# A change to a kernel

A Trainium2 kernel in raw Bass. Each change is traced through the code before it is run; then its result is given, and at the end why.

## The inputs

From the reference program:

~~~python
D_MODEL = 1024
BATCH = 1
SEQ = 1024
DEPTH = 2
GRID_W = 64
HEAD_DIM = 64
N_BRANCH = 4
BRANCH_W = 256
Q_BLOCK = 128
ROPE_THETA = 10000.0
EPS = 1e-6
NEG_INF = -1e30
MLA_HEADS = 4
MLA_Q_LORA = 256
MLA_KV_LORA = 128
MLA_NOPE = 64
MLA_ROPE = 32
MLA_V = 64
GQA_HEADS = 4
GQA_KV_HEADS = 2
DIL_PATTERNS = ((128, 1), (512, 4), (2048, 16))
DIL_GROUPS = 3
DIL_HEADS = 4
WIN_HEADS = 4
WIN_KV_HEADS = 2
WIN_HALF = 128
WIN_BLOCK = 128
T5_BUCKETS = 32
T5_MAX_DIST = 1024
T5_HEADS = DIL_GROUPS * DIL_HEADS + WIN_HEADS
IN_WIDTHS = (
    MLA_Q_LORA, MLA_KV_LORA, MLA_ROPE,
    GQA_HEADS * HEAD_DIM, GQA_KV_HEADS * HEAD_DIM, GQA_KV_HEADS * HEAD_DIM,
    DIL_GROUPS * DIL_HEADS * HEAD_DIM, DIL_GROUPS * DIL_HEADS * HEAD_DIM, DIL_GROUPS * DIL_HEADS * HEAD_DIM,
    WIN_HEADS * HEAD_DIM, WIN_KV_HEADS * HEAD_DIM, WIN_KV_HEADS * HEAD_DIM,
    N_BRANCH * BRANCH_W,
    N_BRANCH * D_MODEL,
)
IN_WIDTH = sum(IN_WIDTHS)
_drawn_inputs = setup_inputs
def setup_inputs(seed: int = 0) -> dict:
    key = jax.random.key(seed)
    ks = jax.random.split(key, 16)
    f32 = jnp.float32
    def nrm(k, shape, scale):
        return jax.random.normal(k, shape, f32) * scale
    def gain(k, shape):
        return 1.0 + 0.05 * jax.random.normal(k, shape, f32)
    return {
        "x": nrm(ks[0], (BATCH, SEQ, D_MODEL), 1.0),
        "norm_g": gain(ks[1], (DEPTH, D_MODEL)),
        "w_in": nrm(ks[2], (DEPTH, D_MODEL, IN_WIDTH), D_MODEL ** -0.5),
        "mla_q_norm_g": gain(ks[3], (DEPTH, MLA_Q_LORA)),
        "mla_kv_norm_g": gain(ks[4], (DEPTH, MLA_KV_LORA)),
        "w_mla_q_up": nrm(ks[5], (DEPTH, MLA_Q_LORA, MLA_HEADS * (MLA_NOPE + MLA_ROPE)), MLA_Q_LORA ** -0.5),
        "w_mla_kv_up": nrm(ks[6], (DEPTH, MLA_KV_LORA, MLA_HEADS * (MLA_NOPE + MLA_V)), MLA_KV_LORA ** -0.5),
        "gqa_q_norm_g": gain(ks[7], (DEPTH, HEAD_DIM)),
        "gqa_k_norm_g": gain(ks[8], (DEPTH, HEAD_DIM)),
        "win_sink": nrm(ks[9], (DEPTH, WIN_HEADS), 0.5),
        "t5_table": nrm(ks[10], (T5_BUCKETS, T5_HEADS), 0.2),
        "w_branch": nrm(ks[11], (DEPTH, N_BRANCH, BRANCH_W, D_MODEL), BRANCH_W ** -0.5),
        "w_out": nrm(ks[12], (DEPTH, D_MODEL, D_MODEL), D_MODEL ** -0.5),
        "final_norm_g": gain(ks[13], (D_MODEL,)),
    }
def setup_inputs(seed=0):
    import zlib
    import numpy as np
    out = dict(_drawn_inputs(seed))
    spreads = {}
    factors = {'norm_g': 6.371,
     'mla_q_norm_g': 8.0,
     'mla_kv_norm_g': 8.0,
     'gqa_q_norm_g': 8.0,
     'gqa_k_norm_g': 8.0,
     'win_sink': 8.0,
     't5_table': 4.069}
    for name, (base, spread) in spreads.items():
        noise = np.random.default_rng([zlib.crc32(name.encode()), seed]).standard_normal(out[name].shape)
        drawn = base * np.exp(spread * noise) if base else spread * noise
        out[name] = jnp.asarray(drawn.astype(out[name].dtype))
    for name, factor in factors.items():
        out[name] = (out[name] * factor).astype(out[name].dtype)
    return out
~~~

## The kernel

This version passes the check below. Parts that the changes do not touch are left out, as marked.

~~~python
from contextlib import ExitStack
import numpy as np
import concourse.bass as bass
from concourse import mybir
F32 = mybir.dt.float32
F32R = mybir.dt.float32r
ALU = mybir.AluOpType
ACT = mybir.ActivationFunctionType
AX = mybir.AxisListType
P = 128
S = 1024
D = 1024
DEPTH = 2
ST = S // P
KC = D // P
HALF = 512
NB = 4
BW = 256
BC = BW // P
HD = 64
HEADS = 4
# ... lines 22 to 58 left out
    for kind, ((half, dilation), stride) in enumerate(zip(PATTERNS + ((WIN, 1),), STRIDES + (1,))):
# ... lines 60 to 79 left out
class Counts:
    def __init__(self):
        self.total = {}
    def inc(self, ins, sem, n=1):
        ins.then_inc(sem, n)
        self.total[sem] = self.total.get(sem, 0) + n
class Chain:
    def __init__(self, eng, sem, counts):
        self.eng, self.sem, self.counts, self.n = eng, sem, counts, 0
    def add(self, ins):
# ... lines 90 to 93 left out
def build(nc, x, norm_g, w_in, q_norm_g, kv_norm_g, w_q_up, w_kv_up, gqa_q_g, gqa_k_g, win_sink,
          t5_table, w_branch, w_out, final_g, c_onehot, c_mask, c_rope_a, c_rope_b, c_ident,
          out):
    with ExitStack() as ctx:
        def sb(name, shape, dt=F32):
            return ctx.enter_context(nc.sbuf_tensor(name, shape, dt))
        def lent(name, shape):
            with nc.sbuf_tensor(name, shape, F32R) as t:
                return t
        def sem(name):
            return ctx.enter_context(nc.semaphore(name))
        ctx.enter_context(nc.allow_non_contiguous_dma(reason="gains of one layer, by channel"))
        xres = nc.dram_tensor("xres", [S, D], F32, kind="Internal").ap()
        toep = nc.dram_tensor("toep", [T5_HEADS, P * TOEP], F32, kind="Internal").ap()
        dil_out = nc.dram_tensor("dil_out", [GROUPS, S, BC * 2 * REC], F32, kind="Internal").ap()
        xh = sb("xh", [P, KC, S], F32R)
        xl = sb("xl", [P, KC, S], F32R)
        acc = sb("acc", [P, KC * S])
        acc_x = acc[:, :].rearrange("p (t d) -> p t d", t=ST)
# ... lines 113 to 118 stand in the diff
        pt_hi = yh[:, :, :].rearrange("p c s -> p (c s)").rearrange("p (j n) -> p j n", n=2 * P)
        pt_lo = yl[:, :, :].rearrange("p c s -> p (c s)").rearrange("p (j n) -> p j n", n=2 * P)
        gs = sb("gs", [P, BC, S])
        wraw = sb("wraw", [P, 2, WSLOT, P])
        wh = sb("wh", [P, 2, WSLOT, P], F32R)
# ... lines 124 to 130 stand in the diff
        bv = att[:, 3 * S:4 * S].rearrange("p (t c) -> p t c", t=ST)
        cqT = [gs[:, 0, :], att[:, 0:S]]
        ckT = [gs[:, 1, :], att[:, S:2 * S]]
        cv = [a.rearrange("p (t c) -> p t c", c=P) for a in (rows_buf[:, :], att[:, 2 * S:2 * S + 12 * P])]
# ... lines 135 to 146 stand in the diff
        sig_mid = wup[:, 0:2 * HALF].rearrange("p (b n) -> p b n", b=2)
        b_last = rows_buf[:, 0:6 * HD]
        yn = rows_buf[:, 6 * HD:6 * HD + 2 * BW].rearrange("p (b c) -> p b c", b=2)
        rope_a = sb("rope_a", [P, ST, 2, ROPE])
        rope_b = sb("rope_b", [P, ST, 2, HD])
        ident = sb("ident", [P, P])
        fold = sb("fold", [P, HD])
        gcol = sb("gcol", [P, KC + 3])
        gqg = sb("gqg", [P, 2, HD])
        nsink = sb("nsink", [P, HEADS])
# ... lines 157 to 186 left out
        a_sin = prob_flat[:, 1888:2048].rearrange("p (h c) -> p h c", h=5)
        a_kn = pt_flat[:, 0:768].rearrange("p (b h c) -> p b h c", b=2, h=4)
        bias_flat = biasb[:, :, :].rearrange("p h c -> p (h c)")
        b_w = 6 * HD
        b_rows = [prob_flat[:, t * b_w:(t + 1) * b_w] for t in range(5)] + [
            pt_flat[:, t * b_w:(t + 1) * b_w] for t in range(2)] + [b_last]
        b_out = bias_flat[:, 0:2 * b_w].rearrange("p (b c) -> p b c", b=2)
        b_cos = bias_flat[:, 2 * b_w:3 * b_w]
        b_sin = bias_flat[:, 3 * b_w:4 * b_w]
        yc = prob[:, :, :].rearrange("p b (t c) -> p b t c", t=4)
        d_min = pt_flat[:, 0:16].rearrange("p (t h) -> p t h", t=4)
        d_rec = pt_flat[:, 16:32].rearrange("p (t h) -> p t h", t=4)
        d_arg, d_exp = pt_flat[:, 32:80], pt_flat[:, 80:128]
# ... lines 200 to 202 left out
        xg = att[:, 0:2 * S].rearrange("p (b k t) -> p b k t", b=2, k=KC)
        sig = gs[:, :, :].rearrange("p c s -> p (c s)").rearrange("p (b n) -> p b n", b=4)
        fin_g = att[:, 0:D]
        fin_x = att[:, D:3 * D].rearrange("p (b n) -> p b n", b=2)
        squares = att[:, 2 * S:4 * S].rearrange("p (b n) -> p b n", b=2)
        ps = ctx.enter_context(nc.psum_tensor("ps", [P, 8, HALF], F32))
# ... lines 209 to 248 left out
        t_ready = sem("t_ready")
        t_freed_dve = sem("t_freed_dve")
        t_freed_act = sem("t_freed_act")
        up_ready = sem("up_ready")
# ... lines 253 to 258 stand in the diff
        pv_done = sem("pv_done")
        v_rest = sem("v_rest")
# ... lines 261 to 263 left out
        o_freed_dve = sem("o_freed_dve")
# ... lines 265 to 282 left out
        pool_chain = sem("pool_chain")
        layer_sems = raw_in + x_in + dil_stored + bias_in + [
# ... lines 285 to 291 stand in the diff
        late_sems = [out_ready, out_added, x_sq, var_set, rstd_set, dve_chain, act_chain, pool_chain]
        out_stored = sem("out_stored")
# ... lines 294 to 303 left out
        tgroups = []
        t_counts = {"dve": 0, "act": 0}
        def tgroup(who):
            t_counts[who] += 1
            tgroups.append((who, t_counts[who]))
            return len(tgroups) - 1
        def wait_tbank(eng, g):
            if g >= 2:
                who, n = tgroups[g - 2]
                eng.wait_ge(t_freed_dve if who == "dve" else t_freed_act, n)
        units = []
        o_counts = {"dve": 0, "act": 0}
        def unit(q, k, bias, chunks, who, **more):
            s = len(units)
            w = 2 if bias is None else 1
            ring, size = (2, S) if bias is None else (4, HALF if "sink" in more else 2 * P)
            u = dict(q=q, k=k, bias=bias, chunks=chunks, who=who, groups=[], ring=ring, nk=k.shape[1],
                     logits=ps[:, s % 2 * w:(s % 2 + 1) * w, :].rearrange("p b n -> p (b n)"),
                     prob=prob_flat[:, s % ring * size:(s % ring + 1) * size], **more)
            u["o"] = ps[:, 6 + s % 2, 0:HD]
            if bias is None:
                u["product"] = ps[:, 6 + s // 2 % 2, 0:2 * P]
                u["o"] = ps[:, 6 + s // 2 % 2, (s % 2 + 4) * HD:(s % 2 + 5) * HD]
            o_counts[who] += 1
            u["o_count"] = o_counts[who]
            units.append(u)
            return len(units) - 1
        def plain_chunks(v):
            return [(P, P * j, v(j)) for j in range(ST)]
        branches = []
        for n in range(NB):
# ... lines 335 to 344 left out
            if n == 0:
                t = []
                u0 = len(units)
                for st, h, e in ((a, b, c) for a in range(0, ST, 2) for b in range(HEADS) for c in range(2)):
                    unit(aqT[0:QA, h, (st + e) * P:(st + e + 1) * P], akT[0:QA, h, :], None,
                         plain_chunks(lambda j: va[:, j, h, :]), "dve", st=st + e, head=h)
                b["passes"].append(dict(tiles=t, units=(u0, len(units))))
            elif n == 1:
                t = []
                u0 = len(units)
# ... lines 355 to 363 stand in the diff
                    L = S // r
                    table_g = bias_mid if g == 1 else biasb
                    for hp in range(2):
                        t = [tile([(C_OFF + w * C_W + g * BW + hp * P, P, 0)]) for w in (2, 0, 1)]
# ... lines 368 to 395 left out
            else:
# ... lines 397 to 400 left out
                for st in range(ST):
                    lo, hi = max(0, st - 1), min(ST, st + 2)
                    for h in range(HEADS):
                        kv = h // 2
# ... lines 405 to 452 left out
                if y_by_tile and u0 <= s - ly < u1 and units[s - ly]["head"] == HEADS - 1:
                    y.append(tgroup("dve"))
            return y
        def dense_steps(b):
            u0, u1 = b["span"]
            tiles_at_once = 2 if b["n"] == 0 else 1
            for s in range(u0, u1 + 5):
# ... lines 460 to 464 left out
                last = (i - 4) // 4
# ... lines 466 to 474 left out
        for b in branches:
            n = b["n"]
            if n == 0:
                b["prep"] = {}
                for s in range(ST + 3):
                    if s < ST:
                        b["prep"]["cq", s] = tgroup("dve")
                    if 0 <= s - 3:
                        b["prep"]["q", s - 3] = tgroup("act")
                        b["prep"]["k", s - 3] = tgroup("act")
# ... lines 485 to 488 left out
            for v in b["passes"][0]["v_groups"]:
                v[0] = tgroup("act")
            b["y"] = plan_dense(b) if n < 2 else plan_units(*b["span"], n != 2, b["passes"] if n == 2 else ())
# ... lines 492 to 498 stand in the diff
        fill_bank, fill_freed_at = [], []
        tile_used_at = {}
        merges = toks = silus = copies = 0
        for b in branches:
# ... lines 503 to 505 left out
            for p in steps:
                tt = b["gate_tiles"] if p is b else p["tiles"]
                p["gate_fill" if p is b else "fill"] = len(fill_bank)
# ... lines 509 to 545 left out
        def _(sp):
# ... lines 547 to 551 left out
            sp.dma_start(ident[:, :], c_ident).then_inc(tables_in, 16)
# ... lines 553 to 559 left out
            with sp.Fori(0, DEPTH) as l:
# ... lines 561 to 613 left out
                sp.wait_ge(exp_done, c_u0)
                load_bias(0)
                load_bias(1)
                for i, p in enumerate(dil_passes):
                    if i == 4:
                        sp.wait_ge(exp_done, dil_passes[2]["units"][0])
# ... lines 620 to 628 left out
                sp.wait_ge(exp_done, c_u1)
# ... lines 630 to 650 left out
        def _(pe):
# ... lines 652 to 662 left out
            with pe.Fori(0, DEPTH) as l:
                inc = counts.inc
                def split_product(dst, n, lhs, rhs, ks):
                    last = None
                    for i, k in enumerate(ks):
# ... lines 668 to 670 left out
                        last = pe.matmul(dst, al, bh, start=False, stop=i == len(ks) - 1)
                    return last
                def by_channel(dst, t, half, ks=range(KC), act=None):
                    toks = slice(half * HALF, (half + 1) * HALF)
# ... lines 675 to 690 left out
                def one_product(dst, t, half, m, ks=range(KC), act=None):
                    i, form = divmod(m, 3)
                    k = ks[i]
                    toks = slice(half * HALF, (half + 1) * HALF)
# ... lines 695 to 718 left out
                def wait_operands(p):
                    pe.wait_ge(t_freed_act, tgroups[p["v_groups"][-1][0]][1])
# ... lines 721 to 739 left out
                def tok_step(t, kk, st, bank, w):
                    toks = slice(st * P, (st + 1) * P)
                    dst = ps[:, bank, 0:w]
                    for k in range(2):
                        ah, al = xh[:, 2 * kk + k, toks], xl[:, 2 * kk + k, toks]
                        bh, bl = wh2[:, t % 2, k, 0:w], wl2[:, t % 2, k, 0:w]
                        first, last = kk == 0 and k == 0, kk == 3 and k == 1
# ... lines 747 to 761 left out
                for st in range(ST):
# ... lines 763 to 771 left out
                    for k in range(KC):
                        ins = pe.transpose(ps[:, 2 * (st % 2) + k // 4, (k % 4) * P:(k % 4 + 1) * P],
                                           prob[:, st % 2, k * P:(k + 1) * P], ident[:, :])
                    inc(ins, xt_ready)
                pg = 0
                def logits(s):
# ... lines 778 to 784 stand in the diff
                    for g, chunks in units[s]["groups"]:
                        wait_tbank(pe, g)
                        for i, (m, c0, _) in enumerate(chunks):
                            ins = pe.transpose(ps[0:m, 4 + g % 2, i * P:(i + 1) * P],
                                               units[s]["prob"][:, c0:c0 + m], ident[:, :])
                        inc(ins, t_ready)
                def values(s, u0):
                    nonlocal pg
                    u = units[s]
                    if s - 2 >= u0:
                        v = units[s - 2]
                        pe.wait_ge(o_freed_dve if v["who"] == "dve" else o_freed_act, v["o_count"])
                    n, total = 0, len(u["chunks"])
                    for g, chunks in u["groups"]:
                        who, count = tgroups[g]
                        pe.wait_ge(t_freed_dve if who == "dve" else t_freed_act, count)
# ... lines 801 to 810 left out
                def dense_attention(b):
                    y = iter(b["y"])
                    for s, begins, transposed, product, folded, tiles in dense_steps(b):
                        if begins:
                            if s - 2 >= b["span"][0]:
                                pe.wait_ge(exp_done, s - 1)
                            logits(s)
                        for st in tiles:
                            v = [u for u in units[:s - 4] if u["st"] == st][-1]
                            pe.wait_ge(o_freed_dve, v["o_count"])
                            y_transposes(next(y), yn[:, st % 2, :])
                        if product is not None:
                            u = units[product]
                            if product - 4 >= b["span"][0]:
                                pe.wait_ge(o_freed_dve, units[product - 4]["o_count"])
                            pe.wait_ge(t_freed_dve, tgroups[u["groups"][-1][0]][1])
# ... lines 827 to 838 left out
                        if not begins and s - b["span"][1] < 4:
                            i = s - b["span"][1]
                            pe.wait_ge(exp_done, s if i == 0 else b["span"][1])
                            if b["n"] == 0:
                                pe.wait_ge(w_split, branches[1]["tok_tiles"][0] + 1)
# ... lines 844 to 846 left out
                    for v in units[b["span"][1] - 2:b["span"][1]]:
                        pe.wait_ge(o_freed_dve, v["o_count"])
# ... lines 849 to 859 left out
                for b in branches:
# ... lines 861 to 900 left out
                    if n == 0:
                        pe.wait_ge(upw_in, 32)
                        for s in range(ST + 3):
                            fills_part(b["gate_fill"], b["gate_tiles"], PREP_PART * s, PREP_PART * (s + 1))
                            if s < ST:
                                g = b["prep"]["cq", s]
                                pe.wait_ge(cq_set, s + 1)
# ... lines 908 to 912 left out
                            if 0 <= s - 1 < ST:
                                i = s - 1
                                pe.wait_ge(t_freed_dve, tgroups[b["prep"]["cq", i]][1])
                                if i >= 1:
                                    pe.wait_ge(up_freed, i)
# ... lines 918 to 923 left out
                            if 0 <= s - 3:
                                i = s - 3
                                pe.wait_ge(rope_set, i + 1)
                                for what, src in (("q", a_qn), ("k", a_kn)):
                                    g = b["prep"][what, i]
                                    wait_tbank(pe, g)
                                    for h in range(HEADS):
                                        ins = pe.transpose(ps[0:QA, 4 + g % 2, h * P:(h + 1) * P],
                                                           src[:, i % 2, h, :], ident[:, :])
                                    inc(ins, t_ready)
# ... lines 934 to 941 stand in the diff
                        if n == 3:
                            pe.wait_ge(yl_set, 2 * 3)
# ... lines 944 to 948 left out
                    if n >= 2:
                        for s in range(u0, u1 + ly):
                            k, i = divmod(s - u0, 16)
                            if s < u1:
                                if n == 2 and k and i == 0:
                                    wait_operands(b["passes"][k])
                                if s - 2 >= u0:
                                    pe.wait_ge(nm_set, s - 1)
# ... lines 957 to 971 left out
                            if n == 3 and 0 <= s - u1 < 2:
                                pe.wait_ge(nm_set, u1)
                                merge_gate_ahead(b, s - u1)
                            if n != 2 and u0 <= s - ly < u1 and units[s - ly]["head"] == HEADS - 1:
                                v = units[s - ly]
                                pe.wait_ge(o_freed_dve, v["o_count"])
                                y_transposes(next(y), yn[:, v["st"] % 2, :])
                        for v in units[u1 - 2:u1]:
                            pe.wait_ge(o_freed_dve if v["who"] == "dve" else o_freed_act, v["o_count"])
                    if n == 2:
                        pe.wait_ge(nm_set, u1)
# ... lines 983 to 986 left out
                    pe.wait_ge(exp_done, b["passes"][-1]["units"][1])
                    last_y = b["y"][-1]
                    pe.wait_ge(t_freed_dve, tgroups[last_y][1])
                    pe.wait_ge(t_freed_act, act_groups_before(last_y))
# ... lines 991 to 994 left out
                    for i, t in enumerate(b["merge_tiles"]):
                        pe.wait_ge(w_split, t + 1)
                        for half in range(2):
# ... lines 998 to 1004 left out
                                pe.wait_ge(yl_set, 2 * n + half + 1)
                            if merged % 16 >= 2:
# ... lines 1007 to 1021 stand in the diff
                            pe.wait_ge(mg_done, merged + (st - 3 if st < 4 else st - 7))
                        if c == 0 and st == 0:
# ... lines 1024 to 1027 left out
                for c in range(2):
                    tok_product(out_tiles[4 * c:4 * c + 4], HALF, enter_out(c), out_ready)
# ... lines 1030 to 1033 left out
        def _(act):
            act.wait_ge(consts_in, 16 * 3)
            act.activation(onehot_r, onehot, ACT.Copy).then_inc(onehot_set, 1)
# ... lines 1037 to 1043 left out
            with act.Fori(0, DEPTH) as l:
                inc = counts.inc
                chain = Chain(act, act_chain, counts)
                def empty_group(g, dst, src, scale=1.0):
                    act.wait_ge(t_ready, g + 1)
                    inc(act.activation(dst, src, ACT.Copy, scale=scale), t_freed_act)
# ... lines 1050 to 1059 left out
                def exps(s, u0):
                    u = units[s]
                    act.wait_ge(nm_set, s + 1)
                    dst = u["prob"][:, 0:u["nk"]]
                    if u["bias"] is None:
                        src = u["logits"]
                        if s - 2 >= u0:
                            act.wait_ge(t_ready, units[s - 2]["groups"][-1][0] + 1)
# ... lines 1068 to 1079 left out
                def dilated_out(s):
                    u = units[s]
                    act.wait_ge(pv_done, s + 1)
# ... lines 1083 to 1087 left out
                    act.wait_ge(exp_done, s + 1)
# ... lines 1089 to 1097 left out
                def empty_fill(p, j, n):
# ... lines 1099 to 1104 left out
                    toks = slice(half * HALF, (half + 1) * HALF)
# ... lines 1106 to 1141 left out
                def split_high(n):
                    act.wait_ge(t_freed_dve, tgroups[branches[n]["y"][-1]][1])
                    for half in range(2):
                        toks = slice(half * HALF, (half + 1) * HALF)
                        inc(act.activation(yh[:, :, toks], gs[:, :, toks], ACT.Copy), yh_set)
                merged = 0
                for b in branches:
# ... lines 1149 to 1174 left out
                    if n == 0:
                        for s in range(1, ST + 4):
# ... lines 1177 to 1179 left out
                            if s - 1 < ST:
                                i = s - 1
                                act.wait_ge(up_ready, i + 1)
                                if i >= 2:
                                    act.wait_ge(t_ready, b["prep"]["k", i - 2] + 1)
                                heads = ps[:, 7, :].rearrange("p (h c) -> p h c", h=HEADS)
# ... lines 1186 to 1203 left out
                    if n < 2:
                        for s, begins, transposed, product, _, _ in dense_steps(b):
                            if product is not None:
                                pair = product // 2
                                act.wait_ge(pair_ready, pair + 1)
                                if pair >= 2:
                                    act.wait_ge(pv_done, 2 * pair - 2)
                                inc(act.activation(pair_out[:, pair % 2, :], units[product]["product"], ACT.Copy),
                                    pair_emptied)
                            if transposed is not None:
                                for i, (g, _) in enumerate(units[transposed]["groups"]):
                                    act.wait_ge(t_ready, g + 1)
# ... lines 1216 to 1221 left out
                    if n >= 2:
                        for s in range(u0, u1 + lv):
# ... lines 1224 to 1242 left out
                            if u0 <= s - lt < u1:
                                for g, chunks in units[s - lt]["groups"]:
                                    if tgroups[g][0] == "act":
                                        if pg >= 2:
                                            act.wait_ge(pv_done, pg_unit[pg - 2] + 1)
                                        empty_group(g, ptsb[:, pg % 2, :], ps[:, 4 + g % 2, :])
# ... lines 1249 to 1254 left out
                        merged += 2 * KC
                        continue
                    split_high(n)
# ... lines 1258 to 1266 stand in the diff
                    for i in range(2 * KC):
                        if merged == 8 * KC - 1:
                            act.wait_ge(gates_done, 1)
# ... lines 1270 to 1280 stand in the diff
                    act.wait_ge(out_added, ST + st + 1)
                    if st >= 2:
# ... lines 1283 to 1290 left out
            for st in range(ST):
                if st >= 2:
                    act.wait_ge(fin_done, st - 1)
                act.activation(fin_x[:, st % 2, :], acc_x[:, st, :], ACT.Copy, scale=rstd[:, st:st + 1]).then_inc(fin_scaled, 1)
        @block.vector
        def _(dve):
# ... lines 1297 to 1303 left out
            dve.tensor_tensor(spread_lo, over_columns, spread_hi.bitcast(F32), ALU.subtract).then_inc(table_spread, 1)
            for h in range(T5_HEADS):
# ... lines 1306 to 1309 left out
                dve.tensor_tensor(toep_rows[h % len(toep_rows)], ps[:, h % 2, :], maskrow[:, kind * TOEP:(kind + 1) * TOEP],
                                  ALU.add).then_inc(toep_masked, 1)
            dve.wait_ge(tables_in, 16 * 3)
            dve.tensor_tensor(fold[:, :], ident[:, 0:HD], ident[:, HD:2 * HD], ALU.add).then_inc(fold_set, 1)
            dve.wait_ge(first_sq, ST)
            dve.tensor_scalar(var[:, 0:ST], stat[:, 0:ST], 1.0 / D, EPS, ALU.mult, ALU.add).then_inc(first_var, 1)
            with dve.Fori(0, DEPTH) as l:
# ... lines 1317 to 1324 left out
                for s in range(ST + 1):
# ... lines 1326 to 1335 left out
                    if 0 <= s - 1:
                        st = s - 1
                        toks = slice(st * P, (st + 1) * P)
# ... lines 1339 to 1349 left out
                def maxima(s, u0):
                    u = units[s]
                    dve.wait_ge(lg_ready, s + 1)
# ... lines 1353 to 1360 left out
                        inc(dve.tensor_reduce(dst, u["logits"], AX.X, ALU.min), nm_set)
                        return
                    if s - u["ring"] >= u0:
                        dve.wait_ge(t_ready, units[s - u["ring"]]["groups"][-1][0] + 1)
# ... lines 1365 to 1369 left out
                        inc(dve.tensor_tensor(dst, mx[:, s % U_MAX:s % U_MAX + 1], nsink[:, u["head"]:u["head"] + 1], ALU.min), nm_set)
                    else:
                        inc(ins, nm_set)
                def outputs(s):
                    u = units[s]
                    dve.wait_ge(exp_done, s + 1)
# ... lines 1376 to 1379 left out
                    dve.wait_ge(pv_done, (s | 1) + 1 if u["bias"] is None else s + 1)
                    h = u["head"]
                    inc(dve.tensor_scalar(yn[:, u["st"] % 2, h * HD:(h + 1) * HD], u["o"],
                                          rs[:, s % U_MAX:s % U_MAX + 1], None, ALU.mult), o_freed_dve)
                def gated(g, st):
                    toks = slice(st * P, (st + 1) * P)
                    dve.wait_ge(t_ready, g + 1)
# ... lines 1387 to 1401 left out
                def silu(b, j):
                    c, half = divmod(j, 2)
                    toks = slice(half * HALF, (half + 1) * HALF)
# ... lines 1405 to 1420 left out
                for b in branches:
# ... lines 1422 to 1425 left out
                    if n == 0:
# ... lines 1427 to 1432 left out
                        for s in range(ST + 4):
                            if s + 1 < ST:
                                scale_latents(s + 1)
                            if s < ST:
                                g = b["prep"]["cq", s]
                                dve.wait_ge(t_ready, g + 1)
                                if s >= 2:
                                    dve.wait_ge(up_ready, s - 1)
# ... lines 1441 to 1447 left out
                            if 0 <= s - 2 < ST:
                                i = s - 2
                                q5 = a_qn[:, i % 2, :, :]
                                dve.wait_ge(up_freed, i + 1)
# ... lines 1452 to 1467 left out
                                dve.wait_ge(rope_set, i + 1)
                            if 0 <= s - 1 < ST:
                                i = s - 1
                                dve.wait_ge(up_freed, i + 1)
# ... lines 1472 to 1498 left out
                    if n >= 2:
                        for s in range(u0, u1 + ly):
# ... lines 1501 to 1506 left out
                            if u0 <= s - lt < u1:
                                for g, chunks in units[s - lt]["groups"]:
                                    if tgroups[g][0] == "dve":
                                        if pg >= 2:
                                            dve.wait_ge(pv_done, pg_unit[pg - 2] + 1)
                                        dve.wait_ge(t_ready, g + 1)
# ... lines 1513 to 1531 left out
                    if n == 2:
                        for half in range(2):
# ... lines 1534 to 1540 left out
                            for g in range(GROUPS):
                                ins = dve.tensor_tensor(d_arg4[:, g], d_min, field(g, HD), ALU.subtract)
# ... lines 1543 to 1563 left out
                    for half in range(2):
                        toks = slice(half * HALF, (half + 1) * HALF)
# ... lines 1566 to 1571 left out
                    if n == 0:
                        for st in range(ST):
                            dve.wait_ge(tok_freed, ST + st + 1)
                            inc(dve.tensor_tensor(vb[st][:, :, HD:], ps[:, st, BW + P:].rearrange("p (h c) -> p h c", h=2),
                                                  vb[st][:, :, 0:HD].bitcast(F32), ALU.subtract), v_rest)
                    for i in range(2 * KC):
                        c, half = divmod(i, 2)
                        if n == 0 and half == 0 and c < 4:
                            if c == 0:
                                dve.wait_ge(tok_freed, 2 * ST)
                            for st in (2 * c, 2 * c + 1):
                                step(dve.tensor_tensor(b_cos, b_rows[st], b_rows[st], ALU.mult))
                                step(dve.tensor_reduce(stat[:, 6 * st:6 * st + 6],
                                                       b_cos.rearrange("p (h c) -> p h c", h=6), AX.X, ALU.add))
# ... lines 1586 to 1593 stand in the diff
                                    return a.rearrange("p (g x c) -> p g x c", x=2, c=16)[:, :, x1, :]
                                rows = heads(b_rows[st])
                                step(dve.tensor_tensor(
                                    rows, rows, rstd[:, 6 * st:6 * st + 6].unsqueeze(2).to_broadcast([P, 6, HD]), ALU.mult))
                                for a, lo, hi in ((0, 0, 4), (1, 4, 6)):
                                    chain.add(dve.tensor_tensor(
                                        rows[:, lo:hi, :], rows[:, lo:hi, :],
                                        gqg[:, a, :].unsqueeze(1).to_broadcast([P, hi - lo, HD]), ALU.mult))
                                chain.settle()
                                chain.add(dve.tensor_tensor(
                                    heads(b_cos), rows, rope_b[:, st, 0, :].unsqueeze(1).to_broadcast([P, 6, HD]), ALU.mult))
                                for x1 in range(2):
                                    for a in range(2):
                                        at = a * 32 + x1 * 16
                                        of = a * 32 + (1 - x1) * 16
                                        chain.add(dve.tensor_tensor(
                                            heads(b_sin)[:, :, at:at + 16], rows[:, :, of:of + 16],
# ... lines 1611 to 1623 stand in the diff
                    c, st = divmod(o, ST)
                    dst = acc_x[:, st, c * HALF:(c + 1) * HALF]
                    if c == 0:
                        dve.wait_ge(x_in[st], 16)
                    dve.wait_ge(out_ready, o + 1)
                    inc(dve.tensor_tensor(dst, ps[:, st, :], dst, ALU.add), out_added)
                    if o == 2 * ST - 1:
                        for lo, hi in ((0, ST - 1), (ST - 1, ST)):
                            dve.wait_ge(x_sq, hi)
                            inc(dve.tensor_scalar(var[:, lo:hi], stat[:, lo:hi], 1.0 / D, EPS, ALU.mult, ALU.add), var_set)
# ... lines 1634 to 1641 left out
        def _(pool):
# ... lines 1643 to 1645 left out
            with pool.Fori(0, DEPTH) as l:
# ... lines 1647 to 1649 left out
                def split(t):
# ... lines 1651 to 1662 left out
                    for i, (raw, high, rest) in enumerate(parts):
# ... lines 1664 to 1670 left out
                        ins = pool.tensor_tensor(rest, raw, high.bitcast(F32), ALU.subtract)
# ... lines 1672 to 1700 left out
                pool.sem_inc(layer_go, 1)
_INS = ["x", "norm_g", "w_in", "mla_q_norm_g", "mla_kv_norm_g", "w_mla_q_up", "w_mla_kv_up",
        "gqa_q_norm_g", "gqa_k_norm_g", "win_sink", "t5_table", "w_branch", "w_out", "final_norm_g"]
# ... lines 1704 to 1710 stand in the diff
        arrays[f"in_{name}_dram"] = a
        args.append(nc.dram_tensor(f"in_{name}_dram", a.shape, mybir.dt.from_np(a.dtype), kind="ExternalInput").ap())
    args.append(nc.dram_tensor("out_0_dram", (1, S, D), F32, kind="ExternalOutput").ap())
# ... lines 1714 to 1716 left out
~~~

## The check

Each version is built for the chip and then run in the instruction-level simulator with its race detector on. The run must end, and the outputs must be finite and agree with the reference within bounds. A version can fail by a data race, a semaphore race, a deadlock, NaN or inf, wrong values, a read of memory that it has not written, or a refusal by the build. The simulator fills memory that was never written with NaN and refuses most reads of bytes that still belong to an earlier tile. The race detector takes semaphore waits and drains, with what follows from them, as order. Queue order serves between TensorE's matmuls and transposes, except in the row-tile case below; on another engine it does not order a compute instruction's write after an earlier compute instruction's read, whatever the distance. It also counts as data races, when nothing orders them, two engines on one PSUM bank and 32-partition quadrant, reads included; two matmuls from different row tiles of one tiling mode into one bank and quadrant; and two Pool instructions in which different Q7 cores both read or both write the same 16 partitions, the cores being counted from each operand's start partition. A wait on an engine's compute instruction covers its earlier compute instructions. Most reads of SBUF or PSUM bytes last written under another tensor's name are refused, padding included.

## Change 1, to the kernel above

~~~diff
--- before.py
+++ after.py
@@ -113,6 +113,7 @@
         acc_m = acc[:, :].rearrange("p (k s) -> p k s", k=KC)
         aqT = acc[:, 0:4 * S].rearrange("p (h s) -> p h s", h=HEADS)
         akT = acc[:, 4 * S:8 * S].rearrange("p (h s) -> p h s", h=HEADS)
+        rows_split = lent("rows_split", [P, 12 * P])
         rows_buf = sb("rows_buf", [P, 12 * P])
         yh = sb("yh", [P, BC, S], F32R)
         yl = sb("yl", [P, BC, S], F32R)
@@ -124,7 +125,6 @@
         wl = sb("wl", [P, 2, WSLOT, P], F32R)
         att_split = lent("att_split", [P, 4096])
         att = sb("att", [P, 4096])
-        bqkT = att[:, 0:3 * S].rearrange("p (c s) -> p c s", c=3)
         araw = att[:, 4096 - ST * A_W:].rearrange("p (t c) -> p t c", t=ST)
         bqT = att[:, 0:2 * S].rearrange("p (c s) -> p c s", c=2)
         bkT = att[:, 2 * S:3 * S]
@@ -135,12 +135,15 @@
         dil = att[:, 0:4 * GROUPS * HEADS * REC].rearrange("p (t g h f) -> p t g h f", t=4, g=GROUPS, h=HEADS)
         biasb = sb("biasb", [P, HEADS, 3 * P])
         prob = sb("prob", [P, 2, S])
+        pt_split = lent("pt_split", [P, 2 * HALF])
         ptsb = sb("ptsb", [P, 2, HALF])
         wup_split = lent("wup_split", [P, 2 * HEADS * QA + HEADS * 2 * HD])
         wup = sb("wup", [P, 2 * HEADS * QA + HEADS * 2 * HD])
+        bq_stack = att_split[:, :].rearrange("p (h s) -> p h s", h=HEADS)
+        bk_stack = sb("bk_stack", [P, 2, 2, S], F32R)
         va = att_split[:, :].rearrange("p (t h c) -> p t h c", t=ST, h=HEADS)
-        vb_halves = [a.rearrange("p (t h c) -> p t h c", t=4, h=2) for a in (att_split[:, 3 * S:], wup_split[:, 0:S])]
-        vb = [vb_halves[st // 4][:, st % 4] for st in range(ST)]
+        vb = [a[:, o:o + 2 * P].rearrange("p (h c) -> p h c", h=2) for a, o in
+              [(wup_split, 2 * P * i) for i in range(5)] + [(rows_split, 7 * P), (rows_split, 9 * P), (pt_split, 6 * P)]]
         wqup = wup[:, 0:2 * HEADS * QA].rearrange("p (k c) -> p k c", k=2)
         wkvup = wup[:, 2 * HEADS * QA:]
         bias_mid = wup[:, 0:HEADS * 2 * P].rearrange("p (h c) -> p h c", h=HEADS)
@@ -253,6 +256,7 @@
         up_freed = sem("up_freed")
         cq_set = sem("cq_set")
         rope_set = sem("rope_set")
+        stack_high = sem("stack_high")
         lg_ready = sem("lg_ready")
         nm_set = sem("nm_set")
         exp_done = sem("exp_done")
@@ -285,7 +289,7 @@
             gates_done, gates_ahead, v_rest, pt_high, pair_ready, pair_emptied, w_hi, w_split, params_in,
             upw_in, x_sq, var_set, rstd_set, xn_set, xt_ready, xg_set, xh_set, xl_set, tok_used, tok_ready,
             tok_freed, fill_ready, fill_freed, silu_set, silu_done, t_ready, t_freed_dve, t_freed_act,
-            up_ready, up_freed, cq_set, rope_set, lg_ready, nm_set, exp_done, pv_done, o_freed_dve,
+            up_ready, up_freed, cq_set, rope_set, stack_high, lg_ready, nm_set, exp_done, pv_done, o_freed_dve,
             o_freed_act, yn_set, dil_in, dil_diff, dil_exp, yh_set, yl_set, mg_ready, sig_set, mg_done,
             out_ready, out_added, xres_stored, dve_chain, act_chain, pool_chain]
         mid_sems = raw_in + x_in + [w_hi, w_split, tok_used, xh_set, xl_set]
@@ -355,9 +359,9 @@
                 for st in range(ST):
                     for h in range(HEADS):
                         kv = h // 2
-                        unit(bqT[kv * HD:(kv + 1) * HD, h % 2, st * P:(st + 1) * P],
-                             bkT[kv * HD:(kv + 1) * HD, :], None,
-                             plain_chunks(lambda j: vb[j][:, kv, :]), "dve", st=st, head=h)
+                        unit(bq_stack[:, h, st * P:(st + 1) * P], bk_stack[:, kv, 0, :], None,
+                             plain_chunks(lambda j: vb[j][:, kv, :]), "dve", st=st, head=h,
+                             k_rest=bk_stack[:, kv, 1, :])
                 b["passes"].append(dict(tiles=t, units=(u0, len(units))))
             elif n == 2:
                 for g, r in enumerate(STRIDES):
@@ -492,7 +496,7 @@
             if n == 2:
                 b["y"] = [tgroup("dve") for _ in range(ST)]
             if n == 0:
-                prep_next = [tgroup("act") for _ in range(ST)]
+                prep_next = [(tgroup("dve"), tgroup("dve")) for _ in range(ST)]
         branches[1]["prep"] = prep_next
         def act_groups_before(g):
             return max([n for who, n in tgroups[:g] if who == "act"], default=0)
@@ -778,7 +782,10 @@
                     u = units[s]
                     for c in range(0, u["nk"], HALF):
                         w = min(HALF, u["nk"] - c)
-                        ins = pe.matmul(u["logits"][:, c:c + w], u["q"], u["k"][:, c:c + w], start=True, stop=True)
+                        rest = u.get("k_rest")
+                        ins = pe.matmul(u["logits"][:, c:c + w], u["q"], u["k"][:, c:c + w], start=True, stop=rest is None)
+                        if rest is not None:
+                            ins = pe.matmul(u["logits"][:, c:c + w], u["q"], rest[:, c:c + w], start=False, stop=True)
                     inc(ins, lg_ready)
                 def transposes(s):
                     pe.wait_ge(exp_done, s + 1)
@@ -934,8 +941,10 @@
                         pe.wait_ge(up_freed, ST)
                         pe.wait_ge(v_rest, ST)
                     if n < 2:
-                        last = b["prep"]["k", ST - 1] if n == 0 else b["prep"][ST - 1]
-                        pe.wait_ge(t_freed_act, tgroups[last][1])
+                        if n == 0:
+                            pe.wait_ge(t_freed_act, tgroups[b["prep"]["k", ST - 1]][1])
+                        else:
+                            pe.wait_ge(t_freed_dve, tgroups[b["prep"][ST - 1][1]][1])
                         pe.wait_ge(*fill_freed_at[p["fill_end"] - 1])
                     else:
                         wait_operands(p)
@@ -1007,15 +1016,15 @@
                                 pe.wait_ge(mg_done, merged - 1)
                             inc(by_channel(ps[:, 6 + merged % 2, :], t, half, range(KC, WSLOT), (yh, yl)), mg_ready)
                             merged += 1
-                        if n == 0 and i >= 4:
-                            for st in (2 * (i - 4), 2 * (i - 4) + 1):
-                                g = branches[1]["prep"][st]
+                            if n == 0 and i >= 4:
+                                st = 2 * (i - 4) + half
                                 pe.wait_ge(rope_set, ST + st + 1)
-                                wait_tbank(pe, g)
-                                for j in range(3):
-                                    ins = pe.transpose(ps[:, 4 + g % 2, j * P:(j + 1) * P],
-                                                       b_out[:, st % 2, j * P:(j + 1) * P], ident[:, :])
-                                inc(ins, t_ready)
+                                for g, heads in zip(branches[1]["prep"][st], (range(4), range(4, 6))):
+                                    wait_tbank(pe, g)
+                                    for j, h in enumerate(heads):
+                                        twice = b_out[:, st % 2, h * HD:(h + 1) * HD].unsqueeze(1).to_broadcast([P, 2, HD])
+                                        ins = pe.transpose(ps[:, 4 + g % 2, j * P:(j + 1) * P], twice, ident[:, :])
+                                    inc(ins, t_ready)
                 def enter_out(c):
                     def enter(kk, st):
                         if c == 0 and kk == 0 and st not in (4, 5):
@@ -1258,9 +1267,7 @@
                     if n == 0:
                         for st in range(ST):
                             act.wait_ge(tok_ready, ST + st + 1)
-                            act.activation(b_rows[st][:, 0:BW].rearrange("p (b a c) -> p b a c", a=2, b=2),
-                                           ps[:, st, 0:BW].rearrange("p (a b c) -> p b a c", a=2, b=2), ACT.Copy)
-                            act.activation(b_rows[st][:, BW:], ps[:, st, BW:BW + P], ACT.Copy)
+                            act.activation(b_rows[st], ps[:, st, 0:BW + P], ACT.Copy)
                             inc(act.activation(vb[st][:, :, 0:HD], ps[:, st, BW + P:].rearrange("p (h c) -> p h c", h=2),
                                                ACT.Copy), tok_freed)
                     act.wait_ge(yl_set, 2 * (n + 1))
@@ -1270,11 +1277,14 @@
                             merged_high(0)
                         merge_gate(merged, merged % 4, sig[:, merged % 4, :], 4)
                         merged += 1
-                        if n == 0 and i % 2 and i // 2 >= 4:
-                            for st in (2 * (i // 2 - 4), 2 * (i // 2 - 4) + 1):
-                                g = branches[1]["prep"][st]
-                                empty_group(g, bqkT[:, :, st * P:(st + 1) * P],
-                                            ps[:, 4 + g % 2, 0:3 * P].rearrange("p (c t) -> p c t", c=3))
+                        if n == 0 and i >= KC:
+                            st = i - KC
+                            for g, high in zip(branches[1]["prep"][st], (bq_stack, bk_stack[:, :, 0, :])):
+                                act.wait_ge(t_ready, g + 1)
+                                c = high.shape[1]
+                                inc(act.activation(high[:, :, st * P:(st + 1) * P],
+                                                   ps[:, 4 + g % 2, 0:c * P].rearrange("p (c t) -> p c t", c=c),
+                                                   ACT.Copy), stack_high)
                 for k in range(1, KC):
                     merged_high(k)
                 for st in range(ST):
@@ -1586,8 +1596,8 @@
                         if n == 0 and half == 0 and c == 3:
                             step(dve.tensor_scalar(stat[:, 0:6 * ST], stat[:, 0:6 * ST], 1.0 / HD, None, ALU.mult))
                             rsqrt_mean(6 * ST)
-                        if n == 0 and half == 0 and c >= 4:
-                            for st in (2 * (c - 4), 2 * (c - 4) + 1):
+                        if n == 0 and c >= 4:
+                            for st in (2 * (c - 4) + half,):
                                 def heads(a):
                                     return a.rearrange("p (h c) -> p h c", h=6)
                                 def part(a, x1):
@@ -1611,13 +1621,25 @@
                                             rope_b[:, st, 1, at:at + 16].unsqueeze(1).to_broadcast([P, 6, 16]), ALU.mult))
                                 chain.settle()
                                 if st >= 2:
-                                    dve.wait_ge(t_ready, branches[1]["prep"][st - 2] + 1)
+                                    dve.wait_ge(t_ready, branches[1]["prep"][st - 2][1] + 1)
                                 inc(dve.tensor_tensor(b_out[:, st % 2, :], b_cos, b_sin, ALU.add), rope_set)
                                 dve.wait_ge(rope_set, ST + st + 1)
                         if merged == 8 * KC - 1:
                             merged_rest(0)
                         merge_product(merged, i, 6 + merged % 2, sig[:, merged % 4, :])
                         merged += 1
+                        if n == 0 and c >= 4:
+                            st = i - KC
+                            gq, gk = branches[1]["prep"][st]
+                            toks = slice(st * P, (st + 1) * P)
+                            dve.wait_ge(stack_high, 2 * st + 1)
+                            rest = bq_stack[HD:, :, toks]
+                            inc(dve.tensor_tensor(rest, ps[HD:, 4 + gq % 2, :].rearrange("p (c t) -> p c t", c=HEADS),
+                                                  rest.bitcast(F32), ALU.subtract), t_freed_dve)
+                            dve.wait_ge(stack_high, 2 * st + 2)
+                            inc(dve.tensor_tensor(bk_stack[:, :, 1, toks],
+                                                  ps[:, 4 + gk % 2, 0:2 * P].rearrange("p (c t) -> p c t", c=2),
+                                                  bk_stack[:, :, 0, toks].bitcast(F32), ALU.subtract), t_freed_dve)
                 for k in range(1, KC):
                     merged_rest(k)
                 for o in range(2 * ST):
@@ -1704,7 +1726,7 @@
 def kernel(**inputs):
     import concourse.bacc as bacc
     from concourse.bass_utils import run_bass_kernel_spmd
-    nc = bacc.Bacc("TRN2", target_bir_lowering=False, num_devices=1)
+    nc = bacc.Bacc("TRN2", target_bir_lowering=False, num_devices=1, dynamic_dma_scratch_size=1024)
     arrays, args = {}, []
     given = [(name, np.ascontiguousarray(inputs[name])) for name in _INS]
     for name, a in given + list(shape_constants().items()):
~~~

### Trace

1. Hunks in order.
   - `rows_split` is lent before `rows_buf`.
   - `bqkT` is dropped.
   - `pt_split` is lent before `ptsb`. `bq_stack` is a view of all of `att_split`, `bk_stack` is a new F32R tensor, and `vb` moves to `wup_split`, `rows_split` and `pt_split`.
   - `stack_high` is created and added to `layer_sems`.
   - Branch 1 units use K=128 operands plus `k_rest`.
   - `prep_next` becomes eight pairs of DVE groups.
   - `logits` gains a second accumulating matmul.
   - PE's branch 1 wait moves to `t_freed_dve`.
   - PE transposes run per half, in two groups with doubled heads.
   - ACT copies `b_rows` straight and writes the high parts.
   - DVE does one RoPE tile per `i`, then the subtractions into the rests.
   - The DMA scratch is set to 1024.

2. Space. `bk_stack` is 2·2·1024·4 = 16,384 B per partition. `lent` frees at once, so the lent names add nothing. If the scratch argument counts bytes per partition, it falls from 16,384 to 1,024, giving back 15,360; net growth is 1,024 B. The printed tensors, with WSLOT = 10, come in KiB to 32+32+32+6+8+8+8+30+16+6+8+4+5, then about 7.3 for the rope tables, `ident`, `fold`, gains and sinks. That is about 202.3, or 218.3 with `bk_stack`. The Trainium skill's SBUF page gives 224 KiB active, so about 4.7 KiB remain for the tensors of lines 157 to 186. Those are left out, so the total cannot be formed. The old version left them about 5.7. This stays a risk without evidence of overflow. The shown DMAs are issued from `sp`, which does not use the software ring; whether any is issued from Pool is not printed.

3. Do the `vb` slots collide? `wup_split` has 2·4·96+512 = 1280 columns, exactly five slots of 256. `rows_split` slots are 896:1152 and 1152:1408 of 1536. `b_last` ends at 384 and `yn` at 384+512 = 896, so they abut without overlap. The `pt_split` slot is 768:1024; `a_kn` and `b_rows[5:7]` both end at 768. Each lent name precedes a tensor of equal size, as `att_split` does `att`. The views give [P,2,128]: high 0:64, rest 64:128, as `vb[st][:, :, HD:]` expects.

4. Names and later reuse. `cv[0]` spans all of `rows_buf`, `yn` included, so it cannot be live while branch 1's `yn` is. Branch 2 writes `ptsb` only after a later `t_ready` from PE, after PE's reads of `vb[7]`. `wup_split` 1024:1280 was `wkvup`, consumed in branch 0's prep. Fills of the later branches are partly unprinted; no shown line reads a moved byte under its old name before a write.

5. `bq_stack` covers columns 0:4096 of `att_split`, including `va`. Can ACT overwrite `va` too early? `split_high(0)` waits `t_freed_dve` for the last y group, whose transposes PE issues after `o_freed_dve` of the last units. ACT only then reaches the merge. The old layout also used 3S:4S here, for `vb`. Closed by that wait.

6. Values. Old rows were permuted to heads 0,2,1,3; the straight copy gives 0..5. `range(4)` are queries and `range(4, 6)` keys, matching the `gqg` split (0,4),(4,6). `twice` is [128,2,64], so a transpose yields the head on partitions 0–63 and again on 64–127. ACT writes the rounded value on all 128; DVE replaces partitions 64–127 of q by q minus high. K high and K rest fill both halves. The two matmuls sum qh·kh + ql·kh and qh·kl + ql·kl: the full product, not a doubled one. Each 512-column half is its own bank, with `start=True` once and then `start=False`.

7. Operand legality. Query transposes fill 4·128 = 512 fp32, one bank; keys fill 256. The stride-zero dimension is a free-dimension one, after dim 0. The query subtraction has PSUM partition 64, SBUF partition 64 and output 64, shape [64,4,128]; only one input is PSUM. The key one is [128,2,128]. Whether the builder's `transpose` takes a three-dimensional input of this form is not shown on any printed line.

8. Group counts. `prep_next` follows `b["y"]`, and DVE increments `t_freed_dve` after all of branch 0's y work, in order gq, gk per `st`. The planned numbers therefore match. ACT no longer increments `t_freed_act` for them, and they no longer count in `t_counts["act"]`. Sixteen groups instead of eight keep the bank parity of what follows.

9. Does the handoff cycle? Trip i=8: DVE ropes st 0 and raises `rope_set` to ST+1. PE has issued product 8, transposes gq and gk, and raises `t_ready` twice. ACT passes `merge_gate`, writes gq high (`stack_high` 1) and gk high (2). DVE does `merge_product`, then waits 1 and 2 and frees both groups. Trip i=9: PE's gq waits the group two earlier, gq of st 0, freed in the previous DVE trip.

10. Middle trip i=12, st=4: DVE waits `t_ready` for `prep[2][1] + 1` before overwriting `b_out[:, 0, :]`, covering both groups of st 2. PE's product waits `mg_done, merged - 1` (11), so merges 0 to 10 suffice; DVE has passed them. DVE's subtractions for st 3 need ACT and PE of trip 11 only. Last trip i=15, st=7: ACT raises `stack_high` to 16 and DVE waits 15, then 16. PE's new code is inside the `half` loop, so `st = 2 * (i - 4) + half` reaches 7. No trip needs a later one.

11. PSUM collisions. gq and gk are consecutive groups, hence different banks of 4 and 5. ACT reads gq, then DVE reads it after `stack_high`; ACT meanwhile reads gk in the other bank. DVE touches gk only after count 2·st+2. PE returns to a bank only after `t_freed_dve` of its previous group, and DVE's increment follows ACT's read through `stack_high`. The merge uses banks 6 and 7 for products and `merged % 4` for gates. Closed.

12. Branch 1 entry. PE waits `t_freed_dve` for `prep[ST - 1][1]`. DVE's final subtraction waited `stack_high` 16, so the ACT writes of both stacks and of `vb` are included, and DVE's `vb` rests precede it. The removed `t_freed_act` wait loses nothing.

13. Semaphore and reuse. Only ACT increments `stack_high`, DVE waits on it, and it joins `layer_sems` with its neighbours. In the next layer ACT's write of `bk_stack` follows a `t_ready` that PE raises after all its earlier matmuls. `tok_freed` stays on ACT's last copy and covers the shortened `b_rows` copy.

14. Weighing. No fault follows from the printed lines. The riskiest new access is DVE's read of banks 4 and 5 beside ACT's, closed by `dve.wait_ge(stack_high, 2 * st + 1)` and its successor. What remains open is the unprinted remainder of the SBUF total and the builder's acceptance of the broadcast transpose input; if it fails, a build refusal is likeliest. The forecast is a pass.

Verdict before the run: it passes the check (chance of passing: 79 in 100).

### Result

The version was refused by the build.

~~~text
AssertionError: matmul: the stationary operand (lhsT) lowers to [[1536, 128], [0, 2], [1, 64]], which must be a [K, M] pattern with exactly one free dimension (got 3 dims including the partition dim); slice or rearrange lhsT so its free dims merge (the compiler back end: "RHS AP can only have one free dimension")
  line 1736, in kernel: build(nc, *args)
  line 654, in build: @block.tensor
  line 1026, in _: ins = pe.transpose(ps[:, 4 + g % 2, j * P:(j + 1) * P], twice, ident[:, :])
~~~

## Trying a fix

The build refuses PE's new transpose, whose input is the stationary operand. `twice` adds a size-2 dimension of step 0 to one head of `b_out`: `[1536, 128]` is the partition step of `biasb` (4·3·128 columns), `[0, 2]` the repeat and `[1, 64]` the head. Steps 0 and 1 cannot merge, and only one free dimension is allowed. Step 7 left this open. A repair needs 128 adjacent stored columns per head. Six doubled heads take 768 columns, exactly what the two slots of `b_out` hold, so one doubled slot serves: two DVE adds fill its halves, and the second raises `rope_set`. Its reuse must wait for the previous tile's transposes, `st - 1` rather than `st - 2`. No other printed stationary operand repeats columns this way.

~~~diff
--- before.py
+++ after.py
@@ -194,5 +194,5 @@
         b_rows = [prob_flat[:, t * b_w:(t + 1) * b_w] for t in range(5)] + [
             pt_flat[:, t * b_w:(t + 1) * b_w] for t in range(2)] + [b_last]
-        b_out = bias_flat[:, 0:2 * b_w].rearrange("p (b c) -> p b c", b=2)
+        b_out = bias_flat[:, 0:2 * b_w].rearrange("p (h c) -> p h c", h=6)
         b_cos = bias_flat[:, 2 * b_w:3 * b_w]
         b_sin = bias_flat[:, 3 * b_w:4 * b_w]
@@ -1023,6 +1023,5 @@
                                     wait_tbank(pe, g)
                                     for j, h in enumerate(heads):
-                                        twice = b_out[:, st % 2, h * HD:(h + 1) * HD].unsqueeze(1).to_broadcast([P, 2, HD])
-                                        ins = pe.transpose(ps[:, 4 + g % 2, j * P:(j + 1) * P], twice, ident[:, :])
+                                        ins = pe.transpose(ps[:, 4 + g % 2, j * P:(j + 1) * P], b_out[:, h, :], ident[:, :])
                                     inc(ins, t_ready)
                 def enter_out(c):
@@ -1621,7 +1620,9 @@
                                             rope_b[:, st, 1, at:at + 16].unsqueeze(1).to_broadcast([P, 6, 16]), ALU.mult))
                                 chain.settle()
-                                if st >= 2:
-                                    dve.wait_ge(t_ready, branches[1]["prep"][st - 2][1] + 1)
-                                inc(dve.tensor_tensor(b_out[:, st % 2, :], b_cos, b_sin, ALU.add), rope_set)
+                                if st >= 1:
+                                    dve.wait_ge(t_ready, branches[1]["prep"][st - 1][1] + 1)
+                                for a in range(2):
+                                    ins = dve.tensor_tensor(b_out[:, :, a * HD:(a + 1) * HD], heads(b_cos), heads(b_sin), ALU.add)
+                                inc(ins, rope_set)
                                 dve.wait_ge(rope_set, ST + st + 1)
                         if merged == 8 * KC - 1:
~~~

Each transpose now reads 128 adjacent columns, so the operand has one free dimension. The single slot adds no bytes and no cycle: in the previous trip DVE already waited for `stack_high`, which ACT raises after both `t_ready` counts of that tile. `rope_set` still rises once per tile. The refusal stopped the build inside PE's block, so the new ACT and DVE lines, and the data races, are untested; that is the main risk. Chance of passing: 77 in 100.

The patched version passed the check.

The run confirms that the patched version builds and passes the whole check, in the simulator and not on a chip. The patch cures the fault: each doubled head is now stored as 128 adjacent columns. The words "A repair needs 128 adjacent stored columns per head" are stricter than the message, which asks only for one free dimension. It gives up the second slot of `b_out`, but no overlap, since DVE's wait for `stack_high` in the previous trip already followed both transposes of that tile. The other hunks passed only together.

## Why change 1 failed

A transpose's data is the stationary operand of a matmul, and the refusal states the rule, which it quotes from the compiler back end: that operand may have exactly one free dimension. Before the change the input was `b_out[:, st % 2, j * P:(j + 1) * P]`, two different heads in 128 adjacent columns, so its pattern already had that form.

On a chip. The build refuses this version, so no program exists and nothing reaches a chip.

The trace in hindsight. Step 7 stopped short. It noted of `twice` that the stride-zero dimension is "a free-dimension one, after dim 0", which settles the partition rule alone, and left the builder's acceptance as "not shown on any printed line". Step 6 took `twice` as [128,2,64] and went straight to its values, counting on a transpose that the build does not accept. Step 14 named the input as an open risk and a build refusal as the likeliest failure, yet forecast a pass and put the riskiest new access in DVE's read of banks 4 and 5, which was not the fault.

What should have raised the weight: the other printed transpose inputs, such as `prob[:, st % 2, k * P:(k + 1) * P]`, `src[:, i % 2, h, :]` and the removed `b_out[:, st % 2, j * P:(j + 1) * P]`, are indexed down to one free dimension, and this one keeps two. The Trainium skill's TensorE page gives a transpose as `out = in.T @ identity` and a matmul as `lhsT.T @ rhs` with `lhsT` stationary, so the limits of a stationary operand were the thing to test.

The space worry of step 2 did not stop the patched version, which keeps those tensors.

To carry over. When a change feeds a broadcast or rearranged view to a TensorE transpose, or to a matmul as its stationary operand, write out its [step, count] pairs and check that the free dimensions merge into one; a repeat with step 0 in front of a dimension with step 1 does not. Laying the copies out in memory first, as the patch does, gives one free dimension.
